# A change to a kernel

A Trainium2 kernel in raw Bass. Each change is traced through the code before it is run; then its result is given, and at the end why.

## The inputs

From the reference program:

~~~python
D_MODEL = 1024
BATCH = 1
SEQ = 128
DEPTH = 2
DEC_BATCH = 1
DEC_SEQ = 512
PAST_LEN = 128
GRID_W = 64
EPS = 1e-6
HG_HEADS = 8
HG_DK = 64
HG_DV = 64
HG_CHUNK = 32
FORGET_FLOOR = 1e-6
MLA_HEADS = 8
MLA_Q_LORA = 384
MLA_KV_LORA = 256
MLA_NOPE = 64
MLA_ROPE = 32
MLA_V = 64
MLA_SCALE = (MLA_NOPE + MLA_ROPE) ** -0.5
ROPE_AXIS_DIM = MLA_ROPE // 2
ROPE_BASE = 10000.0
Q_BLOCK = 128
MIX_WIDTH = HG_HEADS * HG_DV + MLA_HEADS * MLA_V
IN_WIDTHS = (HG_HEADS * HG_DK, HG_HEADS * HG_DK, HG_HEADS * HG_DK, HG_HEADS * HG_DV, HG_HEADS * HG_DV, MLA_Q_LORA, MLA_KV_LORA, MLA_ROPE)
IN_WIDTH = 3 * HG_HEADS * HG_DK + 2 * HG_HEADS * HG_DV + MLA_Q_LORA + MLA_KV_LORA + MLA_ROPE
PEER_HEADS = 8
PEER_NKEYS = 128
PEER_EXPERTS = PEER_NKEYS * PEER_NKEYS
PEER_DQ = 256
PEER_TOPK = 16
TOK_BLOCK = 128
kernel_name = 'hymba_hgrn2_mla_peer_diffusion_step'
~~~

The reference program's inputs, by name, type and shape:

~~~text
x_prompt: float32 [1, 128, 1024]
x_sample: float32 [1, 512, 1024]
cache_ckv: float32 [1, 2, 128, 256]
cache_kpe: float32 [1, 2, 128, 32]
state_hgrn: float32 [1, 2, 2, 8, 64, 64]
c: float32 [1, 1024]
c_ctx: float32 [1024]
w_ada: float32 [2, 1024, 6144]
b_ada: float32 [2, 6144]
norm_mix: float32 [2, 1024]
w_in: float32 [2, 1024, 3232]
hgrn_lb_logits: float32 [2, 2, 512]
hgrn_norm: float32 [2, 64]
mla_q_norm: float32 [2, 384]
mla_wqb: float32 [2, 384, 768]
mla_kv_norm: float32 [2, 256]
mla_wkvb: float32 [2, 256, 1024]
w_out: float32 [2, 1024, 1024]
norm_ffn: float32 [2, 1024]
peer_wq: float32 [2, 1024, 2048]
peer_keys: float32 [2, 2, 8, 128, 128]
peer_u: float32 [2, 16384, 1024]
peer_v: float32 [2, 16384, 1024]
final_norm: float32 [1024]
~~~

## The kernel

This version passes the check below. Parts that the changes do not touch are left out, as marked.

~~~python
from contextlib import ExitStack
import numpy as np
import concourse.bass as bass
from concourse import mybir
ALU = mybir.AluOpType
ACT = mybir.ActivationFunctionType
AX = mybir.AxisListType
F32 = mybir.dt.float32
I32 = mybir.dt.int32
U32 = mybir.dt.uint32
U8 = mybir.dt.uint8
P = 128
D = 1024
KC = D // P
DEPTH = 2
# ... lines 16 to 19 left out
PASSES = [(g, l) for l in range(DEPTH) for g in range(2)]
# ... lines 21 to 23 left out
H, DK = 8, 64
# ... lines 25 to 48 left out
def masks():
    s, t = np.arange(P)[:, None], np.arange(P)[None, :]
    t = t[:, :HB] + s // HB * HB
    out = np.zeros((2, 3, P, HB), np.int32)
# ... lines 53 to 81 left out
def keys_values(p):
# ... lines 83 to 86 left out
    return out + [(("latT", p), 3 * nt), (("kn", p), 12 if g else 4), (("va", p), 9 if g else 2)]
# ... lines 88 to 192 left out
def raises(step):
# ... lines 194 to 228 left out
    if name in ("kn", "va"):
        n = H // 2 if name == "kn" else NT[a[0]] + PASSES[a[0]][0]
# ... lines 231 to 346 left out
def build(nc, A, O):
    with ExitStack() as ctx:
# ... lines 349 to 364 left out
        wkvb = sb("wkvb", [P, 2, H * P])
        keysT = wkvb[:, :, :].rearrange("p c (s k) -> p (c s) k", k=NK)
# ... lines 367 to 413 left out
        one = sb("one", [P, 1])
# ... lines 415 to 420 left out
        bada = sb("bada", [P, DEPTH, N_ADA])
        nrm = sb("nrm", [P, DEPTH, 2, KC])
        mods = sb("mods", [P, DEPTH, N_ADA, 2])
        Am = sb("Am", [P, DEPTH, 2, KC, 2])
        lbl = sb("lbl", [P, 2, DEPTH, 4])
        lb = sb("lb", [P, 2, DEPTH, 4])
        omlb = sb("omlb", [P, 2, DEPTH, 4])
        hrow = sb("hrow", [P, DEPTH, DK])
# ... lines 429 to 467 left out
        s_wb = sem("s_wb")
# ... lines 469 to 514 left out
        consts = [(ident[:, :], A["ident"]), (cond[:, :, :], A["cond"]), (bada[:, :, :], A["b_ada"]),
                  (nrm[:, :, :, :], A["nrm"]), (lbl[:, :, :, :], A["lbl"])]
        rest = [(staged.rearrange("p (d m t) -> p d m t", d=2, t=HB), A["masks"]), (x[:, 1:5, :], A["x"][:, 1:5, :]),
                (rope[:, :, :, :], A["rope"]), (hrow[:, :, :], A["hrow"])]
# ... lines 519 to 522 left out
        def scan_home(p):
            if p:
                flat = wqbf[:, 0:1024], wqbf[:, 1024:2048], wkvb[:, 0, :], wkvb[:, 1, :]
            else:
                flat = [b[:, 1:3, :].rearrange("p a b -> p (a b)") for b in (V, GT, o)] + [h2[:, 1, :]]
            return [f.rearrange("p (d g t) -> p d g t", d=2, t=P) for f in flat]
        def gain_rows(p):
            if p:
                return hflat[:, 2048:2048 + QL], hflat[:, 2048 + QL:2048 + QL + KVL]
            return V[:, 3, 0:QL], GT[:, 3, 0:KVL]
        Asb1 = h2[:, 1, :].rearrange("p (a t) -> p a t", t=P)
        Uc1 = ring[:, GF:GF + 2, :].rearrange("p d (t n) -> p d t n", t=4)
        def normed_in(p, b):
            return hT0 if p == 0 else hT if b == 0 else hT1
        def products_home(p):
            return ((Asb0, Uc0), (Asb1, Uc1), (Asb, Uc), (Asb, Uc))[p]
        def turned_queries(p):
            return QT if p else QT0
        def part_home(l):
            return part if l else part0
        def latents_home(p):
            return (cqT, ckvT) if p else (cqT0, ckvT0)
        def probabilities(p, t):
            return (Pn1, PT1) if t else (Pn, PT) if p else (P0, PT0)
        def normed_home(p, t):
            return mT2 if (p, t - 1) in SHARED else mT if p else mT0
        def query_home(p, t, half):
            if (p, t - 1) in SHARED:
                return (o, V)[half][:, :, :].rearrange("p a b -> p (a b)")[:, 512:1536].rearrange("p (a t) -> p a t", t=P)
            return qpT[:, 8 * half:8 * half + 8, :]
        def n_small(p):
            return sum(3 * PASSES[i][0] for i in range(p + 1))
        def both(a, b):
            return bass.AP(a.tensor, a.offset, [a.ap[0], [b.offset - a.offset, 2], *a.ap[1:]])
        def halves(arr, d, c):
            return arr[:, d].rearrange("p g (n two c) -> p (g n) two c", two=2, c=c)
        def state_in(p, t, d, nt):
            first = t == 0 if d == 0 else t == nt - 1
            src = S[:, d].rearrange("p g n -> p (g n)") if first else products_home(p)[1][:, d, t - 1 if d == 0 else t + 1]
            return src.rearrange("p (g n) -> p g n", n=DK)
        block = ctx.enter_context(nc.Block())
        @block.sync
        def _(sp):
            for dst, src in consts:
                sp.dma_start(dst, src).then_inc(s_const, 16)
            n = 0
            for k, step in enumerate(PLAN):
                name, a = step[0], step[1:]
                while n < len(WEIGHTS) and WEIGHTS[n][3] == k:
                    array, index, _, _ = WEIGHTS[n]
                    if W_OLD[n] is not None:
                        which, value = WEIGHTS[W_OLD[n]][2]
                        sp.wait_ge(C[which], value)
                    src = A[array]
                    for i in index:
                        src = src[i]
                    dst = weight_slot(n)[:, :, 0:src.shape[2]] if src.shape[2] < P else weight_slot(n)
                    sp.dma_start(dst, src).then_inc(s_w[W_SLOT[n]], 16)
                    n += 1
                if name == "x0":
                    sp.dma_start(x[:, 0, :], A["x"][:, 0, :]).then_inc(s_x0, 16)
                elif name == "rest":
                    for dst, src in rest:
                        sp.dma_start(dst, src).then_inc(s_rest, 16)
                elif name == "small":
                    p, = a
                    g, l = PASSES[p]
                    if g:
                        sp.wait_ge(C["it"], after(("score", p - 1, NT[p - 1] - 1, 1), "it"))
                        sp.wait_ge(C["tk"], U0[p])
                        sp.wait_ge(C["tp"], after(("soft", U0[p] - 1), "tp"))
                        sp.dma_start(ckv[:, 0, :], A["cache_ckv"][l]).then_inc(s_sw, 16)
                        sp.dma_start(kpe[:, 0, :], A["cache_kpe"][l]).then_inc(s_sw, 16)
                        sp.dma_start(S[:, :, :, :], A["state"][l]).then_inc(s_sw, 16)
                elif name == "rows":
                    p, = a
                    if p:
                        sp.wait_ge(C["it"], after(("inc", p, N_IN - 1, NT[p] - 1) if p == 1 else
                                                  ("inp", p, len(BATCHES[p]) - 1, N_IN - 1), "it"))
                    qrow, kvrow = gain_rows(p)
                    sp.dma_start(qrow, A["qrow"][PASSES[p][1]]).then_inc(s_row, 16)
                    sp.dma_start(kvrow, A["kvrow"][PASSES[p][1]]).then_inc(s_row, 16)
                elif name == "wb":
                    p, = a
                    g, l = PASSES[p]
                    if p:
                        sp.wait_ge(C["it"], after(("hg", p, NT[p] - 1, LV - 1), "it"))
                    sp.dma_start(wkvb[:, :, :], A["wkvb"][l]).then_inc(s_wb, 16)
                    sp.dma_start(wqb[:, :, :], A["wqb"][l]).then_inc(s_wb, 16)
                elif name == "stores":
                    p, = a
                    g, l = PASSES[p]
                    if not g:
                        sp.wait_ge(C["ia"], after(("hg", p, 0, LV - 1), "ia"))
                        sp.dma_start(O["state"][l], products_home(p)[1][:, :, 0, :].rearrange("p d (g n) -> p d g n", n=DK))\
                            .then_inc(s_Sst, 16)
                        sp.wait_ge(C["cn"], after(("latn", p), "cn"))
                        sp.dma_start(O["ckv"][l], ckv[:, 0, :]).then_inc(s_out, 16)
                        sp.dma_start(O["kpe"][l], kpe[:, 0, :]).then_inc(s_out, 16)
                elif name == "keys":
                    last = max(i for i in range(k) if PLAN[i][0] in ("va", "score"))
                    sp.wait_ge(C["it"], before(last + 1, "it"))
                    sp.dma_start(keysT, A["keys"][PASSES[a[0]][1]]).then_inc(s_keys, 16)
                elif name == "y":
                    i = a[0] - (NU - 5)
                    if i == 0:
                        sp.wait_ge(C["it"], after(("sc", 3, NT[3] - 1, H - 1), "it"))
                        sp.wait_ge(C["td"], before(len(PLAN), "td"))
                        sp.dma_start(frow, A["frow"]).then_inc(s_frow, 16)
                    sp.wait_ge(C["y"], i + 1)
                    sp.dma_start(O["y"][i], yt[:, i % 2, :]).then_inc(s_yst[i % 2], 16)
            sp.wait_ge(s_out, 16 * 4)
            sp.wait_ge(s_Sst, 16 * 2)
            sp.wait_ge(s_yst[0], 16 * 3)
            sp.wait_ge(s_yst[1], 16 * 2)
        @block.gpsimd
        def _(pool):
            pool.iota(iota16[:, :], [[1, TOPK]], base=0, channel_multiplier=0,
                      allow_small_or_imprecise_dtypes=True).then_inc(s_const, 16)
            for n, (u, col, table, _) in enumerate(GATHERS):
                if table == "peer_u":
                    rows = eidx[:, u % 3, col:col + 1]
                    if col % TOPK == 0:
                        pool.wait_ge(C["eh"], H * u + col // TOPK + 1)
                else:
                    rows = eidxT[:, u % 3, token(col):token(col) + 1]
                    if col == 0:
                        pool.wait_ge(C["te"], after(("soft", u), "te"))
                if n == 0:
                    pool.wait_ge(C["it"], after(("score", 0, 0, 0), "it"))
                    pool.wait_ge(s_Sst, 16)
                if G_OLD[n] is not None:
                    which, value = GATHERS[G_OLD[n]][3]
                    pool.wait_ge(C[which], value)
                elif u:
                    pool.wait_ge(C["it"], after(("hgo", 1, NT[1] - 1), "it"))
                pool.indirect_dma_start(ring[:, G_SLOT[n], :], None, A[table],
                                        bass.IndirectOffsetOnAxis(ap=rows, axis=0),
                                        ).then_inc(s_g[G_SLOT[n]], 16)
        def landed(eng, table, u, col):
            n = GATHER_AT[table, u, col]
            eng.wait_ge(s_g[G_SLOT[n]], 16 * G_TURN[n])
            return ring[:, G_SLOT[n], :]
        @block.tensor
        def _(pe):
            wn = 0
            open_pair = None
            open_tile = None
            items, banks = [], []
            freed = {"ia": 0, "id": 0, "te": 0, "td": 0}
            def wtile():
                nonlocal wn
                pe.wait_ge(s_w[W_SLOT[wn]], 16 * W_TURN[wn])
                wn += 1
                return weight_slot(wn - 1)
            def pair(by):
                n = len(items)
                if n >= 2:
                    pe.wait_ge(C[items[n - 2][0]], items[n - 2][1])
                freed[by] += 1
                items.append((by, freed[by]))
                return pp[:, n % 2, :]
            def bank(by):
                n = len(banks)
                if n >= 2:
                    pe.wait_ge(C[banks[n - 2][0]], banks[n - 2][1])
                freed[by] += 1
                banks.append((by, freed[by]))
                return n % 2
            def transposes(pieces):
                b = bank("te")
# ... lines 694 to 736 left out
                if t == 0:
                    open_tile = wtile()
                out = pair("ia")
                m = P if j < N_IN - 1 else ROPE
                for c in range(KC):
                    ins = nc.tensor.matmul(out[:, 0:m], hT[:, c, t * P:(t + 1) * P], open_tile[:, c, 0:m],
                                           start=(c == 0), stop=(c == KC - 1))
                ins.then_inc(C["it"], 1)
            def recurrence(k, p, t, m):
                lv = before(PLACE["hg", p, t, 0], "lv")
                cols = slice(t * P, (t + 1) * P)
                rows = [slice(0, 64), slice(64, 128)]
                QP, KX, _, _ = scan_home(p)
                gated, _ = products_home(p)
                halves_of = [slice(0, HB), slice(HB, P)]
                if m == 0:
                    pe.wait_ge(C["hk"], before(k, "hk") + int(not same_batch(p, t - 1, t)))
                    out = pair("id")
                    for gg in range(4):
                        for d in range(2):
                            for e, r in enumerate(rows):
                                for b in halves_of:
                                    at = slice(t * P + b.start, t * P + b.stop)
                                    ins = nc.tensor.matmul(out[b, e * 512 + gg * HB:e * 512 + (gg + 1) * HB],
                                                           Kt[r, d, gg, b], sigq[r, gg, at], start=(d == 0), stop=(d == 1))
                    ins.then_inc(C["it"], 1)
                    return
                if m < LV - 1:
                    out = pair("id" if m <= MERGED else "ia")
                    pe.wait_ge(C["lv"], lv + m)
                    across = LEVELS[m - 1] == HB
                    for gg in range(4):
                        for e, r in enumerate(rows):
                            for i, b in enumerate(halves_of):
                                ins = nc.tensor.matmul(out[b, e * 512 + gg * HB:e * 512 + (gg + 1) * HB], KX[r, m % 2, gg, b],
                                                       QP[r, m % 2, gg, halves_of[1 - i] if across else b],
                                                       start=True, stop=True)
                    ins.then_inc(C["it"], 1)
                    return
                out = pair("ia")
                pe.wait_ge(C["id"], after(("hg", p, t, MERGED), "id"))
                pe.wait_ge(C["ia"], after(("hg", p, t, LV - 2), "ia"))
                for hh in range(H):
                    gg, e = hh // 2, hh % 2
                    ins = nc.tensor.matmul(out[:, hh * DK:(hh + 1) * DK], gated[:, 4 * e + gg, :],
                                           V[:, t, hh * DK:(hh + 1) * DK], start=True, stop=True)
                ins.then_inc(C["o"], 1)
                pe.wait_ge(C["lv"], lv + LV - 1)
                transposes([KX[:, 0, gg, :] for gg in range(4)])
                transposes([QP[:, 0, gg, :] for gg in range(4)])
                copied()
                for d in range(2):
                    for gg in range(4):
                        for e in range(2):
                            hh = 2 * gg + e
                            at = 512 + 256 * d + gg * DK
                            ins = nc.tensor.matmul(out[64 * e:64 * e + 64, at:at + DK], KTn[:, d, gg, 64 * e:64 * e + 64],
                                                   V[:, t, hh * DK:(hh + 1) * DK], start=True, stop=True)
                ins.then_inc(C["it"], 1)
            def from_state(k, p, t):
                out = pair("id")
                pe.wait_ge(s_sw, 16 * n_small(p))
                pe.wait_ge(C["S"], before(k, "S"))
                for hh in range(H):
                    gg, e = hh // 2, hh % 2
                    r = slice(64 * e, 64 * e + 64)
                    for d in range(2):
                        ins = nc.tensor.matmul(out[:, 512 * e + gg * DK:512 * e + (gg + 1) * DK],
                                               sigq[r, 4 + 4 * d + gg, t * P:(t + 1) * P],
                                               state_in(p, t, d, NT[p])[r, gg, :], start=(d == 0), stop=(d == 1))
                ins.then_inc(C["it"], 1)
            def latents_T(k, p):
                g = PASSES[p][0]
                pe.wait_ge(C["cn"], after(("latn", p), "cn"))
                pe.wait_ge(s_sw, 16 * n_small(p))
                for t in range(NT[p]):
                    transposes([cq[:, t, i * P:(i + 1) * P] for i in range(3)])
                for t in range(NT[p] + g):
                    transposes([ckv[:, t, i * P:(i + 1) * P] for i in range(2)] + [kpe[:, t, :]])
                copied()
            def keys_T(k, p):
# ... lines 818 to 837 stand in the diff
                b = pair("ia")
                for half in range(2):
                    for c in range(3):
                        ins = nc.tensor.matmul(b[:, half * 512:half * 512 + QL], latents_home(p)[0][:, c, t * P:(t + 1) * P],
                                               wqb[:, c, half * QL:(half + 1) * QL], start=(c == 0), stop=(c == 2))
                ins.then_inc(C["it"], 1)
                pe.wait_ge(C["ia"], freed["ia"])
                if PASSES[p][0]:
                    pe.wait_ge(C["qr"], before(k, "qr") + 1)
                for i in range(2):
                    transposes([qn[:, (4 * i + c) * DQ:(4 * i + c + 1) * DQ] for c in range(4)])
                copied()
            def scores(k, p, t, hh):
                keys = (NT[p] + PASSES[p][0]) * P
                b = pair("ia")
                for k0 in range(0, keys, 512):
                    kn = min(512, keys - k0)
                    ins = nc.tensor.matmul(b[:, k0:k0 + kn], turned_queries(p)[0:DQ, hh, :], kT[0:DQ, hh, k0:k0 + kn],
                                           start=True, stop=True)
                ins.then_inc(C["it"], 1)
            def turned(k, p, t, hh):
                kt_n = NT[p] + PASSES[p][0]
                rows = probabilities(p, t)[0][:, hh % 2, :]
                pe.wait_ge(C["ia"], after(("sc", p, t, hh), "ia"))
                transposes([rows[:, a * P:(a + 1) * P] for a in range(min(4, kt_n))])
                if kt_n > 4:
                    transposes([rows[:, 4 * P:5 * P]])
            def head(k, p, t, hh):
                kt_n = NT[p] + PASSES[p][0]
                b = bank("td")
                pe.wait_ge(C["te"], after(("pt", p, t, hh), "te"))
                for a in range(kt_n):
                    ins = nc.tensor.matmul(tb[:, b, 0:DK], probabilities(p, t)[1][:, hh % 2, a, :],
                                           vatt[:, a, hh * DK:(hh + 1) * DK], start=(a == 0), stop=(a == kt_n - 1))
                ins.then_inc(C["tp"], 1)
            def project_chunk(p, t, i, by, product):
                nonlocal open_pair
                tiles = served(p, t)
                if i * WCH % 8 == 0:
                    open_pair = [pair(by) for _ in tiles]
                for j in range(i * WCH, (i + 1) * WCH):
                    wt = wtile()
                    for a, out in zip(tiles, open_pair):
                        for c in range(KC):
                            ins = product(out[:, j % 8 * P:(j % 8 + 1) * P], wt[:, c, :], normed_home(p, a)[:, c, :], c)
                        if j % 8 == 7:
                            ins.then_inc(C["it"], 1)
                        elif a == tiles[-1]:
                            ins.then_inc(C["wu"], 1)
            def output(k, p, t, i):
                if i == 0:
                    g, l = PASSES[p]
                    gate_row(0, g, l)
                    pe.wait_ge(C["hg"], before(k, "hg"))
                    pe.wait_ge(C["td"], freed["td"])
                    for a in served(p, t):
                        transposes([o[:, a, c * P:(c + 1) * P] for c in range(4)])
                        transposes([att[:, a, c * P:(c + 1) * P] for c in range(4)])
                    copied()
                project_chunk(p, t, i, "id", lambda out, w, m, c: nc.tensor.matmul(
                    out, m, w, start=(c == 0), stop=(c == KC - 1)))
            def peer_queries(k, p, t, i):
                project_chunk(p, t, i, "ia", lambda out, w, m, c: nc.tensor.matmul(
                    out, w, m, start=(c == 0), stop=(c == KC - 1)))
            def sub_key_scores(k, p, t, i):
                pe.wait_ge(C["ia"], freed["ia"])
                pe.wait_ge(s_keys, 16 * before(k, "kl"))
                b = pair("ia")
                for a in range(8):
                    ins = nc.tensor.matmul(b[:, a * P:(a + 1) * P], query_home(p, t, i)[:, a, :], keysT[:, 8 * i + a, :],
                                           start=True, stop=True)
                ins.then_inc(C["it"], 1)
            def modulation(k, l, j):
                def columns(i):
                    b = pair("id")
                    ins = nc.tensor.matmul(b[:, 0:2], part_home(l)[:, i % 2, :], pick2[:, :], start=True, stop=True)
                    ins.then_inc(C["it"], 1)
                wt = wtile()
                out = pair("ia")
                done = freed["ia"]
# ... lines 918 to 956 left out
            do = {"norm": norm, "inp": project, "inc": project_late, "hg": recurrence, "hgo": from_state, "latT": latents_T, "kn": keys_T,
# ... lines 958 to 963 left out
        def _(act):
# ... lines 965 to 1100 left out
            def keys_T(k, p):
                keys = (NT[p] + PASSES[p][0]) * P
                for two in range(H // 2):
                    src = got_pair(before(k, "it") + two)
                    copy(kT[0:64, 2 * two, 0:keys], src[0:64, 0:keys])
                    copy(kT[0:64, 2 * two + 1, 0:keys], src[64:128, 0:keys]).then_inc(C["ia"], 1)
# ... lines 1107 to 1210 left out
            do = {"ada": modulation, "rms": norm_root, "norm": norm, "inp": project, "inc": project_late, "hg": recurrence, "hgfin": out_norm,
                  "latn": latents, "latT": latents_T,
                  "kn": keys_T, "va": values, "q": queries, "sc": scores, "pt": turned, "outp": output,
# ... lines 1214 to 1219 left out
        def _(dve):
# ... lines 1221 to 1259 left out
            def recurrence(k, p, t, step):
# ... lines 1261 to 1275 left out
                def operands(m):
# ... lines 1277 to 1281 left out
                    kb = KX[:, m % 2].rearrange("p g (n two c) -> p (g n) two c", two=2, c=c)
                    qb, q, pb, pf = [arr.rearrange("p g (n two c) -> p g n two c", two=2, c=c)
# ... lines 1284 to 1372 left out
            def latents(k, p):
# ... lines 1374 to 1394 left out
                if g:
                    link(ins)
                    for a in range(nt):
                        vec = kpe[:, 1 + a, :].rearrange("p (x two n) -> p x two n", x=2, two=2)
# ... lines 1399 to 1403 left out
            def queries(k, p, t):
# ... lines 1405 to 1409 left out
                for ax in range(2):
                    vec = qv[:, :, 64 + 16 * ax:80 + 16 * ax].rearrange("p h (two n) -> p h two n", two=2)
# ... lines 1412 to 1532 left out
                if i >= 2:
                    dve.wait_ge(s_yst[i % 2], 16 * (i // 2))
                out = yt[:, i % 2, :]
                rms(k, x[:, i, :], out, sty, D)
                v.scalar_tensor_tensor(out, x[:, i, :], sty[:, 3:4], frow, ALU.mult, ALU.mult).then_inc(C["y"], 1)
            def modulation(k, l, j):
                n, done = before(k, "it") + 1, before(k, "id")
                cols = ([j - 1] if j % SECT else []) + ([j] if j % SECT == SECT - 1 else [])
                for i, col in enumerate(cols):
                    dve.wait_ge(C["it"], n + i + 1)
                    v.tensor_tensor(mods[:, l, col, :], pp[:, (n + i) % 2, 0:2],
                                    bada[:, l, col:col + 1].to_broadcast([P, 2]), ALU.add).then_inc(C["id"], 1)
            def modulation_end(k, l, which):
                dve.wait_ge(C["id"], before(k, "id"))
                a = Am[:, l, which, :, :]
                link(v.tensor_scalar(a, mods[:, l, (3 * which + 1) * KC:(3 * which + 2) * KC, :], 1.0, None, ALU.add))
                v.tensor_tensor(a, a, nrm[:, l, which, :].unsqueeze(2).to_broadcast([P, KC, 2]), ALU.mult)\
                    .then_inc(C["mods"], 1)
            link(v.memset(wz[:, :], 0.0))
            v.memset(cond32[:, :, :], 0.0).then_inc(s_zero, 1)
            dve.wait_ge(s_const, CONST + 16)
            v.tensor_reduce(pick2[:, :], ident[:, :].rearrange("p (q z) -> p z q", z=32)[:, 0:2, :], AX.X, ALU.add)\
                .then_inc(s_zero, 1)
            link(v.memset(one[:, :], 1.0))
            top = lt[:, 2]
            link(v.tensor_tensor(top, lbl[:, :, 0, :], lbl[:, :, 1, :], ALU.max))
            for i in range(DEPTH):
                ins = v.tensor_tensor(lt[:, i], lbl[:, :, i, :], top, ALU.subtract)
                if i == 0:
                    link(ins)
            ins.then_inc(s_lbd, 1)
            dve.wait_ge(s_lbe, 1)
            link(v.tensor_tensor(lt[:, 3], lt[:, 0], lt[:, 1], ALU.add))
            link(v.reciprocal(lt[:, 3], lt[:, 3]))
            link(v.tensor_tensor(lt[:, 0], lt[:, 0], lt[:, 3], ALU.mult))
            link(v.tensor_tensor(lt[:, 1], lt[:, 1], lt[:, 3], ALU.mult))
            link(v.tensor_tensor(lb[:, :, 0, :], lt[:, 0], lt[:, 0], ALU.subtract))
            link(v.tensor_tensor(lt[:, 2], lt[:, 0], lt[:, 1], ALU.add))
            link(v.tensor_tensor(lb[:, :, 1, :], lt[:, 2], lt[:, 0], ALU.subtract))
            link(v.tensor_scalar(omlb[:, :, :, :], lb[:, :, :, :], -1.0, 1.0, ALU.mult, ALU.add))
            do = {"rms": normed, "fgate": forget, "hg": recurrence, "hgS": states, "hgo": from_state, "hgfin": out_norm, "latn": latents,
                  "q": queries, "sc": scores, "pv": head, "outp": output, "topk": topk, "soft": soft, "u": dots, "gelu": gelu,
                  "fin": finish, "y": result, "ada": modulation, "adafin": modulation_end}
            for k, step in enumerate(PLAN):
                if step[0] in do:
                    do[step[0]](k, *step[1:])
def kernel(**inputs):
    import concourse.bacc as _bacc
    from concourse.bass_utils import run_bass_kernel_spmd as _run
    f = {k: np.ascontiguousarray(v) for k, v in inputs.items()}
    def tiles(w, n):
        return np.ascontiguousarray(w.reshape(DEPTH, KC, P, n, P).transpose(0, 3, 2, 1, 4))
    def rows(a):
        return np.ascontiguousarray(np.broadcast_to(a[None], (P,) + a.shape))
    inv = (1.0 / (10000.0 ** (np.arange(0, 16, 2, dtype=np.float32) / np.float32(16)))).astype(np.float32)
    tok = np.arange(DEC)
    ang = np.concatenate([(tok // 64).astype(np.float32)[:, None] * inv,
                          (tok % 64).astype(np.float32)[:, None] * inv], -1).astype(np.float32)
    table = np.stack([np.cos(ang), np.sin(ang)]).astype(np.float32)
    mk = masks()
    n_main = (N_IN - 1) * P
    arrays = {
        "ident": np.eye(P, dtype=np.float32),
        "masks": np.ascontiguousarray(mk.transpose(2, 0, 1, 3)),
        "maskf": np.ascontiguousarray(mk[:, 0].transpose(1, 0, 2)).astype(np.float32),
        "rope": np.ascontiguousarray(table.reshape(2, 4, P, 16).transpose(2, 0, 1, 3)),
        "cond": np.ascontiguousarray(np.stack([f["c_ctx"], f["c"][0]]).reshape(2, KC, P).transpose(2, 1, 0)),
        "b_ada": np.ascontiguousarray(f["b_ada"].reshape(DEPTH, N_ADA, P).transpose(2, 0, 1)),
        "nrm": np.ascontiguousarray(np.stack([f["norm_mix"], f["norm_ffn"]], 1).reshape(DEPTH, 2, KC, P)
                                    .transpose(3, 0, 1, 2)),
        "lbl": np.ascontiguousarray(f["hgrn_lb_logits"].reshape(2, DEPTH, 4, P).transpose(3, 0, 1, 2)),
        "x": np.ascontiguousarray(np.concatenate([f["x_prompt"][0], f["x_sample"][0]]).reshape(5, P, D)
                                  .transpose(1, 0, 2)),
        "qrow": np.ascontiguousarray(np.broadcast_to(f["mla_q_norm"][:, None], (DEPTH, P, QL))),
        "kvrow": np.ascontiguousarray(np.broadcast_to(f["mla_kv_norm"][:, None], (DEPTH, P, KVL))),
        "hrow": rows(f["hgrn_norm"]),
        "frow": rows(f["final_norm"]),
        "w_ada": tiles(f["w_ada"], N_ADA),
        "w_in": tiles(np.ascontiguousarray(f["w_in"][:, :, :n_main]), N_IN - 1),
        "w_in_tail": np.ascontiguousarray(f["w_in"][:, :, n_main:].reshape(DEPTH, KC, P, ROPE).transpose(0, 2, 1, 3)),
# ... lines 1613 to 1620 stand in the diff
        "peer_u": f["peer_u"].reshape(DEPTH * EXPERTS, D), "peer_v": f["peer_v"].reshape(DEPTH * EXPERTS, D),
    }
    outs = {"y": (5, P, D), "ckv": (DEPTH, P, KVL), "kpe": (DEPTH, P, ROPE), "state": (DEPTH, P, 2, 4, DK)}
    nc = _bacc.Bacc("TRN2", target_bir_lowering=False, num_devices=1)
    A = {k: nc.dram_tensor(f"in_{k}", v.shape, mybir.dt.from_np(v.dtype), kind="ExternalInput").ap()
         for k, v in arrays.items()}
    O = {k: nc.dram_tensor(f"out_{k}", s, F32, kind="ExternalOutput").ap() for k, s in outs.items()}
    build(nc, A, O)
    r = _run(nc, [{f"in_{k}": v for k, v in arrays.items()}], core_ids=[0]).results[0]
    y = r["out_y"].reshape(5 * P, D)
    state = r["out_state"].transpose(0, 2, 3, 1, 4).reshape(1, DEPTH, 2, H, DK, DK)
    return (y[None, :SEQ], y[None, SEQ:], r["out_ckv"][None], r["out_kpe"][None], state)
~~~

## The check

Each version is built for the chip and then run in the instruction-level simulator with its race detector on. The run must end, and the outputs must be finite and agree with the reference within bounds. A version can fail by a data race, a semaphore race, a deadlock, NaN or inf, wrong values, a read of memory that it has not written, or a refusal by the build. The simulator fills memory that was never written with NaN and refuses most reads of bytes that still belong to an earlier tile. The race detector takes semaphore waits and drains, with what follows from them, as order. Queue order serves between TensorE's matmuls and transposes, except in the row-tile case below; on another engine it does not order a compute instruction's write after an earlier compute instruction's read, whatever the distance. It also counts as data races, when nothing orders them, two engines on one PSUM bank and 32-partition quadrant, reads included; two matmuls from different row tiles of one tiling mode into one bank and quadrant; and two Pool instructions in which different Q7 cores both read or both write the same 16 partitions, the cores being counted from each operand's start partition. A wait on an engine's compute instruction covers its earlier compute instructions. Most reads of SBUF or PSUM bytes last written under another tensor's name are refused, padding included.

## Change 1, to the kernel above

~~~diff
--- before.py
+++ after.py
@@ -818,20 +818,23 @@
                 keys = (NT[p] + PASSES[p][0]) * P
                 keyed = latents_home(p)[1]
                 pe.wait_ge(s_wb, 32 * (p + 1))
+                w4 = wkvb[:, :, :].rearrange("p c (h n) -> p c h n", h=H)
                 for two in range(H // 2):
                     b = pair("ia")
                     for k0 in range(0, keys, 512):
                         kn = min(512, keys - k0)
                         for c in range(2):
-                            ins = nc.tensor.matmul(b[:, k0:k0 + kn], wkvb[:, c, two * P:(two + 1) * P],
+                            ins = nc.tensor.matmul(b[:, k0:k0 + kn], w4[:, c, 2 * two:2 * two + 2, 0:64],
                                                    keyed[:, c, k0:k0 + kn], start=(c == 0), stop=(c == 1))
                     ins.then_inc(C["it"], 1)
             def values(k, p):
+                w4 = wkvb[:, :, :].rearrange("p c (h n) -> p c h n", h=H)
                 keyed = latents_home(p)[1]
                 for t in range(NT[p] + PASSES[p][0]):
                     b = pair("ia")
                     for c in range(2):
-                        ins = nc.tensor.matmul(b[:, 0:512], keyed[:, c, t * P:(t + 1) * P], wkvb[:, c, 512:1024],
+                        ins = nc.tensor.matmul(b[:, 0:512].rearrange("p (h n) -> p h n", h=H),
+                                               keyed[:, c, t * P:(t + 1) * P], w4[:, c, :, 64:128],
                                                start=(c == 0), stop=(c == 1))
                     ins.then_inc(C["it"], 1)
             def queries(k, p, t):
@@ -1613,8 +1616,7 @@
         "w_out": tiles(f["w_out"], N_OUT),
         "w_q": tiles(f["peer_wq"], N_WQ),
         "wqb": np.ascontiguousarray(f["mla_wqb"].reshape(DEPTH, 3, P, H * DQ).transpose(0, 2, 1, 3)),
-        "wkvb": np.ascontiguousarray(f["mla_wkvb"].reshape(DEPTH, 2, P, H, 2, 64).transpose(0, 2, 1, 4, 3, 5)
-                                     .reshape(DEPTH, P, 2, H * P)),
+        "wkvb": np.ascontiguousarray(f["mla_wkvb"].reshape(DEPTH, 2, P, H * P).transpose(0, 2, 1, 3)),
         "keys": np.ascontiguousarray(f["peer_keys"].transpose(0, 4, 2, 1, 3).reshape(DEPTH, P, 2 * H, NK)),
         "cache_ckv": f["cache_ckv"][0], "cache_kpe": f["cache_kpe"][0],
         "state": np.ascontiguousarray(f["state_hgrn"][0].reshape(DEPTH, 2, 4, P, DK).transpose(0, 3, 1, 2, 4)),
~~~

### Trace

1. Hunks in order.
 - keys_T: adds a view `w4` of `wkvb` as [P, 2, 8, 128]. The stationary operand changes from `wkvb[:, c, two*P:(two+1)*P]` to `w4[:, c, 2*two:2*two+2, 0:64]`, shape [128, 2, 64].
 - values: the same view. The moving operand changes from `wkvb[:, c, 512:1024]` to `w4[:, c, :, 64:128]`, shape [128, 8, 64]. The output becomes `b[:, 0:512]` viewed as [128, 8, 64].
 - host: `wkvb` loses the reorder (h, two, 64) to (two, h, 64), and its shape is built by `reshape(DEPTH, 2, P, H * P).transpose(0, 2, 1, 3)`.
 - No semaphore, buffer size or loop count changes.

2. Host array. Old: axes (l, c, p, h, s, n) transposed by (0,2,1,4,3,5) to (l, p, c, s, h, n), so column = s*512 + h*64 + n. New: (l, c, p, col) to (l, p, c, col), with col = h*128 + s*64 + n. Both are [2, 128, 2, 1024] and contiguous, so the DMA `sp.dma_start(wkvb[:, :, :], A["wkvb"][l])` still moves [128, 2, 1024] into `wkvb` of `[P, 2, H * P]`. Its dtype and total are unchanged.

3. keys_T values. For two=0 the old columns 0..127 were s=0, heads 0 and 1, n 0..63. The new operand has h in {0,1}, offsets 0..63: columns 0..63 and 128..191, which are heads 0 and 1 with s=0. For two=1: heads 2 and 3, columns 256..319 and 384..447. For two=3: heads 6 and 7, columns 768..831 and 896..959. The flattened order is head then n, so output partitions 0..63 hold the even head and 64..127 the odd one. ScalarE's `copy(kT[0:64, 2 * two, ...], src[0:64, ...])` and its neighbour with `src[64:128, ...]` match.

4. Is a stationary operand with two free dimensions legal? Its partitions come from dim 0 with step one row, 2048 elements. Later dims are [128, 2] and [1, 64], element steps within the partition, the form the Trainium skill's SBUF page gives for an engine operand (start address plus step/count pairs). The largest offset for c=1, two=3 is 1024+896+63 = 1983, inside the 2048-element row. The free count is 128, so M=128 and the output needs 128 partitions: `b[:, k0:k0 + kn]` has 128.
 Fast weight load concerns non-fp32 weights with one column step; the array is fed from f32 inputs, and the declaration `sb("wkvb", [P, 2, H * P])` names no other dtype. The helper's default is on a left-out line, but the passing `keysT` and `F32` DMA cannot cast on the SP queue, so the tile has the 4-byte dtype of its source. FWL does not apply to that.

5. Can the matmul builder infer M from [128, 2, 64]? The printed lines already contain multi-dimensional operands elsewhere only on other engines. For the moving side, `nc.tensor.matmul(out, lhsT, rhs)` in printed code uses 2-D operands. The Trainium skill's TensorE page shows 3-D operands for DoubleRow, and no line prints a refusal. The access-pattern form supports it; a builder check that insists on 2-D cannot be seen, so some risk remains here.

6. values. For t=0, c=0: `w4[:, 0, :, 64:128]` is dims [128, 8], [1, 64], columns 64..127, 192..255, up to 960..1023. These are s=1, heads 0..7. Flattened column = h*64+n, equal to the old columns 512..1023. Output `b[:, 0:512].rearrange("p (h n) -> p h n", h=H)` is n=64, contiguous: dims [64, 8], [1, 64]. It covers 512 fp32, 2048 bytes, one bank. Shapes of moving and output agree at [128, 8, 64]. `start` on c=0 and `stop` on c=1 keep the accumulation group. Does the view change the PSUM region? No, same start and bytes, so bank ownership by `pair("ia")` is unchanged.

7. Is `rearrange` legal after slicing? `w4[:, c, :, 64:128]` slices a rearranged view with an integer index, as `wkvb[:, :, :].rearrange("p c (s k) -> p (c s) k", k=NK)` and later slices already do. `(h n)` with h=8 solves n=128 from 1024, and n=64 from 512. `H` is a module constant 8.

8. Other readers of `wkvb`. `keysT` is an alias used for PEER keys, written by the "keys" DMA after the wait on `C["it"]` past "va"/"score"; all columns are overwritten and none depend on the wkvb layout. `scan_home(p)` for p nonzero uses `wkvb[:, 0, :]` and `wkvb[:, 1, :]` as scratch before "wb" reloads them, with `sp.wait_ge(C["it"], after(("hg", p, NT[p] - 1, LV - 1), "it"))`. Layout plays no part.
 Both reading sites of the weight were changed together. A further reader in lines 694 to 736 or 918 to 956 is left out, but only keys and values projections need the matrix, and both are printed.

9. Ordering. keys_T keeps `pe.wait_ge(s_wb, 32 * (p + 1))`, covering both DMAs of each pass. values follows on the same queue, after that wait if "kn" precedes "va", as before. Each pair's last matmul still carries `C["it"]`, and no wait was removed. The moved reads are bytes the same DMA writes, under the tensor `wkvb`.

10. Weighing. Host layout and both strided reads agree column by column, with semaphores and banks unchanged. The riskiest new access is the strided stationary `w4[:, c, 2 * two:2 * two + 2, 0:64]`; its dim 0 gives the partitions and its 2x64 columns fill `src[0:64]` and `src[64:128]` in head order. The remaining doubt is a builder refusal of a multi-dimensional operand. The forecast is a pass.

Verdict before the run: it passes the check (chance of passing: 88 in 100).

### Result

The version was refused by the build.

~~~text
AssertionError: matmul: the stationary operand (lhsT) lowers to [[2048, 128], [128, 2], [1, 64]], which must be a [K, M] pattern with exactly one free dimension (got 3 dims including the partition dim); slice or rearrange lhsT so its free dims merge (the compiler back end: "RHS AP can only have one free dimension")
  line 1630, in kernel: build(nc, A, O)
  line 666, in build: @block.tensor
  line 965, in _: do[step[0]](k, *step[1:])
  line 827, in keys_T: ins = nc.tensor.matmul(b[:, k0:k0 + kn], w4[:, c, 2 * two:2 * two + 2, 0:64],
~~~

## Trying a fix

The message refuses the stationary operand in keys_T: it lowers to [[2048, 128], [128, 2], [1, 64]], and only one free dimension is allowed. The changed line passes `w4[:, c, 2 * two:2 * two + 2, 0:64]`. Heads start 128 columns apart and only 64 columns of each are taken, so the last two dims cannot merge. Step 5 left a builder check open as a doubt, for operands in general. The repair can give each matmul one head's keys, still leaving the even head on partitions 0 to 63 and the odd one on 64 to 127. Splitting each product by head does this and keeps the unpermuted host array. In values the stationary operand, `keyed[:, c, t * P:(t + 1) * P]`, already has one free dimension; only its moving operand and output have two.

~~~diff
--- before.py
+++ after.py
@@ -824,7 +824,8 @@
                     for k0 in range(0, keys, 512):
                         kn = min(512, keys - k0)
-                        for c in range(2):
-                            ins = nc.tensor.matmul(b[:, k0:k0 + kn], w4[:, c, 2 * two:2 * two + 2, 0:64],
-                                                   keyed[:, c, k0:k0 + kn], start=(c == 0), stop=(c == 1))
+                        for e in range(2):
+                            for c in range(2):
+                                ins = nc.tensor.matmul(b[64 * e:64 * e + 64, k0:k0 + kn], w4[:, c, 2 * two + e, 0:64],
+                                                       keyed[:, c, k0:k0 + kn], start=(c == 0), stop=(c == 1))
                     ins.then_inc(C["it"], 1)
             def values(k, p):
~~~

Each stationary operand is now [[2048, 128], [1, 64]]. The two heads accumulate in different quadrants, so one group's `start` leaves the other's bits alone, and both use all 128 rows, hence one row tile. The `KTn` matmuls in recurrence already write such halves. The last matmul still increments `C["it"]` once. What remains is the build's view of the three-dimensional moving operand and output in values, which the first refusal hid; their shapes agree, so a pass is likely. Chance of passing: 90 in 100.

The patched version passed the check.

The run confirms the repair: the split products build, and the three-dimensional moving operand and output in `values`, which the first refusal had kept from being tried, build and give right values; the patched version was not run on a chip. The patch cures the fault for the check and keeps the unpermuted host array. It gives up the single product over two heads: `keys_T` now issues four matmuls per `k0` chunk instead of two.

## Why change 1 failed

The rule comes from the message: a matmul's stationary operand needs exactly one free dimension after lowering. Two free dims merge only if the outer step equals the inner step times the inner count. Before the change the host's reorder protected this line: it laid the key halves of neighbouring heads side by side, so `wkvb[:, c, two * P:(two + 1) * P]` was one run of 128 columns.

On a chip. The build refuses this version, so no program exists and nothing reaches a chip.

The trace in hindsight. Step 4 went wrong. It closed the stationary operand with "the form the Trainium skill's SBUF page gives for an engine operand", taking the general rule for operands as enough for a matmul's weights. That page settles partitions and element steps, not how many free dims a stationary operand may have. Step 5 asked the right question, but answered it with "no line prints a refusal", which is only the absence of a rule, and with "The access-pattern form supports it", which does not hold for a stationary operand; it left just "some risk". It also leaned on DoubleRow's 3D pattern, a special perf mode that this fp32 matmul does not use.

Before the run, the printed stationary operands of the passing code, such as `latents_home(p)[0][:, c, t * P:(t + 1) * P]` and `gated[:, 4 * e + gg, :]`, were a warning: each is sliced to a single free dimension.

The column mapping of steps 2, 3 and 6 holds by recount, and the patched version's right values rest on it. Its run also bears out step 6 on the three-dimensional moving operand and output in `values`: the limit that stopped the change is on the stationary side.

To carry over. When a change alters the access pattern of a matmul's stationary operand, lower it by hand and check that its free dims merge into one (outer step = inner step × inner count); a general operand rule does not settle this.
